# A change to a kernel

A Trainium2 kernel in raw Bass. Each change is traced through the code before it is run; then its result is given, and at the end why.

## The inputs

From the reference program:

~~~python
D_MODEL = 1024
BATCH = 1
SEQ = 1024
DEPTH = 2
DEC_BATCH = 8
DEC_SEQ = 1
PAST_LEN = 1024
PAGE_SIZE = 128
N_MIXERS = 2
N_ATTN_LAYERS = (DEPTH + N_MIXERS - 1) // N_MIXERS
N_RET_LAYERS = DEPTH // N_MIXERS
ATTN_HEAD_DIM = 64
ATTN_HEADS = D_MODEL // ATTN_HEAD_DIM
ATTN_KV_HEADS = 4
WINDOW = 128
ROPE_THETA = 10000.0
RET_KEY_DIM = 256
RET_HEADS = D_MODEL // RET_KEY_DIM
RET_VALUE_DIM = 2 * RET_KEY_DIM
RET_CHUNK = 128
D_FF = 256 * ((8 * D_MODEL // 3 + 255) // 256)
CONV_WIDTH = 3
LN_EPS = 1e-5
GN_EPS = 1e-5
DEEPNORM_ALPHA = (2.0 * DEPTH) ** 0.25
DEEPNORM_BETA = (8.0 * DEPTH) ** -0.25
kernel_name = 'swa_sink_retention_convffn_step'
_drawn_inputs = setup_inputs
def setup_inputs(seed: int = 0) -> dict:
    key = jax.random.key(seed)
    ks = jax.random.split(key, 20)
    def nrm(k, shape, scale):
        return jax.random.normal(k, shape, jnp.float32) * scale
    qkv_dim = (ATTN_HEADS + 2 * ATTN_KV_HEADS) * ATTN_HEAD_DIM
    ret_in_dim = 2 * RET_HEADS * RET_KEY_DIM + 2 * RET_HEADS * RET_VALUE_DIM
    return {
        'x_prompt': nrm(ks[0], (BATCH, SEQ, D_MODEL), 1.0),
        'x_sample': nrm(ks[1], (DEC_BATCH, DEC_SEQ, D_MODEL), 1.0),
        'cache_k_win': nrm(ks[2], (N_ATTN_LAYERS, DEC_BATCH, WINDOW, ATTN_KV_HEADS, ATTN_HEAD_DIM), 1.0),
        'cache_v_win': nrm(ks[3], (N_ATTN_LAYERS, DEC_BATCH, WINDOW, ATTN_KV_HEADS, ATTN_HEAD_DIM), 1.0),
        'state_ret': nrm(ks[4], (N_RET_LAYERS, DEC_BATCH, RET_HEADS, RET_KEY_DIM, RET_VALUE_DIM), 0.1),
        'state_conv': nrm(ks[5], (DEPTH, DEC_BATCH, CONV_WIDTH - 1, D_FF), 1.0),
        'attn_w_qkv': nrm(ks[6], (N_ATTN_LAYERS, D_MODEL, qkv_dim), D_MODEL ** -0.5),
        'attn_sinks': nrm(ks[7], (N_ATTN_LAYERS, ATTN_HEADS), 0.5),
        'attn_w_o': nrm(ks[8], (N_ATTN_LAYERS, ATTN_HEADS * ATTN_HEAD_DIM, D_MODEL), DEEPNORM_BETA * (ATTN_HEADS * ATTN_HEAD_DIM) ** -0.5),
        'ret_w_in': nrm(ks[9], (N_RET_LAYERS, D_MODEL, ret_in_dim), D_MODEL ** -0.5),
        'ret_w_o': nrm(ks[10], (N_RET_LAYERS, RET_HEADS * RET_VALUE_DIM, D_MODEL), DEEPNORM_BETA * (RET_HEADS * RET_VALUE_DIM) ** -0.5),
        'ffn_w_in': nrm(ks[11], (DEPTH, D_MODEL, 2 * D_FF), D_MODEL ** -0.5),
        'ffn_conv_w': nrm(ks[12], (DEPTH, CONV_WIDTH, D_FF), CONV_WIDTH ** -0.5),
        'ffn_conv_b': nrm(ks[13], (DEPTH, D_FF), 0.02),
        'ffn_w_out': nrm(ks[14], (DEPTH, D_FF, D_MODEL), DEEPNORM_BETA * D_FF ** -0.5),
        'ln_mix_g': 1.0 + nrm(ks[15], (DEPTH, D_MODEL), 0.02),
        'ln_mix_b': nrm(ks[16], (DEPTH, D_MODEL), 0.02),
        'ln_ffn_g': 1.0 + nrm(ks[17], (DEPTH, D_MODEL), 0.02),
        'ln_ffn_b': nrm(ks[18], (DEPTH, D_MODEL), 0.02),
    }
def setup_inputs(seed=0):
    import zlib
    import numpy as np
    out = dict(_drawn_inputs(seed))
    spreads = {}
    factors = {'attn_sinks': 46.471, 'ffn_conv_b': 8.0}
    for name, (base, spread) in spreads.items():
        noise = np.random.default_rng([zlib.crc32(name.encode()), seed]).standard_normal(out[name].shape)
        drawn = base * np.exp(spread * noise) if base else spread * noise
        out[name] = __import__('jax').numpy.asarray(drawn.astype(out[name].dtype))
    for name, factor in factors.items():
        out[name] = (out[name] * factor).astype(out[name].dtype)
    return out
~~~

## The kernel

This version passes the check below. Parts that the changes do not touch are left out, as marked.

~~~python
import math
import numpy as np
import concourse.bass as bass
from concourse import mybir
from contextlib import ExitStack
F32 = mybir.dt.float32
F32R = mybir.dt.float32r
ALU = mybir.AluOpType
ACT = mybir.ActivationFunctionType
AXX = mybir.AxisListType.X
P = 128
D = 1024
SEQ = 1024
NS = 8
TOK = SEQ + NS
KT = D // P
NCH = 3
CH = TOK // NCH
HD = 64
NG = 4
# ... lines 21 to 42 left out
def columns(c):
    return slice(c * CH, (c + 1) * CH)
def up_tiles(L):
    out = [(t, kind, ch) for ch in range(NCH) for t in range(BATCH) for kind in range(2)]
    return out + [(BATCH, kind, ch) for kind in range(2) for ch in range(NCH)]
def ret_jobs(h):
    if h == 0:
        return [(j, ch) for ch in range(NCH) for j in range(5)] + [(j, ch) for j in range(5, NT) for ch in range(NCH)]
    return ([(2 * p + e, ch) for p in range(2) for ch in range(NCH) for e in range(2)]
            + [(j, ch) for j in range(4, NT) for ch in range(NCH)])
def job_order():
    jobs = []
    for g in range(NG):
        jobs += [("qkv", g, b) for b in range(NB + 1)] + [("ao", g, q) for q in range(24)]
    def ffn(L):
        out = [("up", L, *t) for t in up_tiles(L)]
        for n in range(NBLK - 2):
            out += [("dn", L, n, q) for q in range(24)]
            out += [("up", L, t, kind, ch) for t in (2 * n + 4, 2 * n + 5) for kind in range(2) for ch in range(NCH)]
        return out + [("fin", L, q) for q in range(24)]
# ... lines 63 to 66 left out
    jobs += [("o3", 0, q) for q in range(24)]
# ... lines 68 to 70 left out
def slab_table():
    slot, last = [], []
    for g in range(NG):
        for j in range(5):
            slot.append(j)
            last.append(J["qkv", g, NB] if j < 3 else J["ao", g, 23])
    def ffn(L, perm):
# ... lines 78 to 85 left out
        ends += [J["fin", L, 23]] * 4
        for e in ends:
            slot.append(perm[(len(slot) - n0) % 6])
            last.append(e)
# ... lines 90 to 92 left out
    for h in range(RH):
        for j in range(NT):
            slot.append((0, 1, 2, 5, 3, 4)[j % 6] if h == 0 else j % 4)
            last.append(max(J["p", h, j, ch] for ch in range(NCH)))
    o0 = len(slot)
    for G in range(8):
        for j in range(2):
            slot.append((2 * G + j) % 4)
            last.append(J["o", G, 23] if G < 6 else J["o3", 0, 23])
    f1 = len(slot)
    ffn(1, (4, 5, 0, 1, 2, 3))
    return slot, last, f0, r0, o0, f1
# ... lines 105 to 130 left out
def up_index(L, t, ch):
    return L * FT * NCH + (ch * BATCH + t if t < BATCH else t * NCH + ch)
def evac_table():
    ev, adds, pairs, plain = {}, 0, 0, 0
    for key in JOBS:
        kind = key[0]
        if kind in ("ao", "dn", "fin", "o", "o3"):
            adds += 1
            ev[key] = ("yadd", adds)
# ... lines 140 to 149 left out
EV = evac_table()
def bank_table():
    bank, before, held = {}, {}, {}
    for n, key in enumerate(JOBS):
        kind = key[0]
        if kind == "qkv" or (kind == "ao" and key[1:] < (NG - 1, 16)):
            continue
        if kind == "ao":
# ... lines 158 to 163 left out
        elif kind == "fin":
# ... lines 165 to 173 left out
        before[key] = held.get(b)
# ... lines 175 to 177 left out
PAIRS = [(key[1], key[2] // 2, key[3]) for key in JOBS if key[0] == "p" and key[2] in (1, 3)]
def pair_job(n):
    h, pair, ch = PAIRS[n]
    return "p", h, 2 * pair + 1, ch
def cv_of(t, ch):
    return t if t < BATCH else ch
def rows_of_state(i):
    h, n = divmod(i, NB)
    return h * (NB - 1) + min(n, NB - 1)
def fillers():
    out = []
    for h in range(1, RH):
        jobs = [("p", h, j, ch) for j, ch in ret_jobs(h)]
        for n in range(NB):
            at = 36 * n // NB
            to = 36 * (n + 1) // NB
            part = jobs[at:to]
            out.append([part[0:1], part[1:2], part[2:3], part[3:4], part[4:]])
    jobs = [("o", G, q) for G in range(6) for q in range(24)]
    for n in range(NB):
        part = jobs[18 * n:18 * n + 18]
        out.append([part[0:4], part[4:8], part[8:12], part[12:15], part[15:18]])
    jobs = [("o3", 0, q) for q in range(8)]
    out.append([jobs[0:1], jobs[1:2], jobs[2:3], jobs[3:4], []])
    out.append([jobs[4:5], jobs[5:6], jobs[6:7], jobs[7:8], []])
# ... lines 203 to 209 stand in the diff
            "inv probs pt pt_hi pt_lo heads heads_hi heads_lo kv_out win_out s_sc s_scc "
            "s_tr s_mx s_ex s_p s_pt s_ptc s_o s_oh s_ol dchain").split()
RET_SEMS = ("m_in dec_in cq0 cq1 cv cg0 cg1 turned q_hi q_lo v_hi v_lo k_hi k_lo inner inn i_hi i_lo kv state out_ "
            "s_hi s_lo stats small root ga back ob ob_hi ob_lo oh_out ol_out st_in0 st_in1 st_out0 st_out1 decay outer "
            "x_in x_ing masks rows xv xv_out vb x_o x_stats x_small x_root x_ga x_back xo xo_hi xo_lo xoh_out xol_out "
            "s_out oin0 oin1 oin2 oin3 oin4 oin5").split()
def after(eng, sem, value):
    if value > 0:
        eng.wait_ge(sem, value)
def ln_bank(u):
    return (3, 4) if u == 0 else (6, 7)
def att_bank(g, q):
    if q < 16:
        return q % 2
    return (0, 1, 5)[q % 3] if g == NG - 1 else (0, 1, 3, 4)[q % 4]
def att_before(g, q):
    same = [r for r in range(q) if att_bank(g, r) == att_bank(g, q)]
    return same[-1] if same else None
PIECES = ((0, W), (W, 3 * W), (3 * W, 6 * W), (6 * W, TOK))
KR, VR = 3, 6
class Kit:
    pass
def build(nc, A):
    ctx = ExitStack()
    with ctx:
        K = Kit()
        K.A = A
        K.S = {n: ctx.enter_context(nc.semaphore(n)) for n in SEMS}
        K.T = {n: ctx.enter_context(nc.semaphore("a_" + n)) for n in ATT_SEMS}
        K.R = {n: ctx.enter_context(nc.semaphore("r_" + n)) for n in RET_SEMS}
        K.bank = [ctx.enter_context(nc.psum_tensor(f"bank{n}", [P, 512], F32)) for n in range(8)]
        def place(at):
            here = [at]
            def sb(name, shape, dt=F32):
                size = 4 * math.prod(shape[1:])
                t = nc.alloc_sbuf_tensor_at(name, shape, dt, offset=here[0], align_bytes=32)
                here[0] += (size + 31) // 32 * 32
                assert here[0] <= TOP, (name, here[0])
                return t
            return sb
        sb = place(BASE)
        K.raw = sb("raw", [P, RAW, SLAB])
        K.wh = sb("wh", [P, 6, SLAB], F32R)
        K.wl = sb("wl", [P, 6, SLAB], F32R)
        K.xh = sb("xh", [P, KT, TOK], F32R)
        K.xl = sb("xl", [P, KT, TOK], F32R)
        K.y = sb("y", [P, KT, TOK])
        K.ident = sb("ident", [P, P])
        K.ones = sb("ones", [P, P])
        K.gbs = sb("gbs", [P, 4, 2, KT])
        K.eps = sb("eps", [P, 1])
        K.taps = sb("taps", [P, FT * 4])
        K.past = sb("past", [P, FT, 2, NS])
        K.cout = sb("cout", [P, FT * 10])
        sb = place(REGION)
        K.ab = sb("f_ab", [P, 3, 2 + TOK])
# ... lines 266 to 273 stand in the diff
        K.a_vl = sb("a_vl", [P, VR, 2, HD], F32R)
        K.a_vf = sb("a_vf", [P, HD])
        K.a_vs2 = sb("a_vs2", [NS, 2, HD])
        K.a_qk = sb("a_qk", [P, 2, 384])
        K.a_prob = sb("a_prob", [P, GH, 2 * W])
        K.a_st = sb("a_st", [P, 8, GH])
        K.a_pth = sb("a_pth", [P, 2, GH * W], F32R)
        K.a_ptl = sb("a_ptl", [P, 2, GH * W], F32R)
        K.a_oh = sb("a_oh", [P, 2, TOK], F32R)
        K.a_ol = sb("a_ol", [P, 2, TOK], F32R)
        K.a_sq = sb("a_sq", [P, 3, NS])
        K.a_kc = sb("a_kc", [P, NS, W])
        K.a_vc = sb("a_vc", [P, NS, HD])
        K.a_ss = sb("a_ss", [P, 32])
        K.a_row = sb("a_row", [1, 32])
        K.a_sp = sb("a_sp", [32, W + 1])
        K.a_sst = sb("a_sst", [32, 8])
        K.a_spt = sb("a_spt", [P, 32])
        K.a_dg = sb("a_dg", [32, 32])
        K.a_pn = sb("a_pn", [NS, 32])
        K.mask = sb("mask", [P, 2 * W])
        K.sinkb = sb("sinkb", [P, NG * GH])
        K.sinkc = sb("sinkc", [32, NG])
        K.same = sb("same", [32, NS])
        K.a_sm = sb("a_sm", [P, GH, 2 * W])
        K.a_t1 = sb("a_t1", [P, 2, 320])
        K.a_t2 = sb("a_t2", [P, 2, 320])
        K.a_qh = sb("a_qh", [P, 256], F32R)
        K.a_ql = sb("a_ql", [P, 256], F32R)
        K.a_kh = sb("a_kh", [P, KR * W], F32R)
        K.a_kl = sb("a_kl", [P, KR * W], F32R)
        K.cosT = sb("cosT", [P, NB + 1, 32])
        K.sinT = sb("sinT", [P, NB + 1, 32])
        sb = place(REGION)
        K.cosR = sb("cosR", [P, TOK])
        K.sinR = sb("sinR", [P, TOK])
        K.prod = sb("p_prod", [P, 4, CH])
        K.rot = sb("p_rot", [P, 2, 2, CH])
        K.plain = sb("p_plain", [P, 2, CH])
        K.ob = sb("r_ob", [P, 4, W])
        K.obh = sb("r_obh", [P, 4, W], F32R)
        K.obl = sb("r_obl", [P, 4, W], F32R)
        K.ga = sb("r_ga", [P, RV])
        K.xv = sb("r_xv", [NS, RV])
        K.xo = sb("r_xo", [P, 4, NS])
        K.xoh = sb("r_xoh", [P, 4, NS], F32R)
        K.xol = sb("r_xol", [P, 4, NS], F32R)
        K.xs = sb("r_xs", [P, 2, NT, NS])
        K.st6 = sb("r_st6", [P, 6])
        K.st = sb("r_st", [P, 8])
        K.xst6 = sb("r_xst6", [NS, 6])
        K.xst = sb("r_xst", [NS, 8])
        K.dec = sb("r_dec", [P, 2, W + 5])
        K.state = sb("r_state", [P, 2, RV])
        K.s0 = sb("r_s0", [P, 2, 2, RV])
        K.vb = sb("r_vb", [P, RV])
        K.cxq = sb("r_cxq", [P, 2, 4, W])
        K.cxv = sb("r_cxv", [P, 4, W])
        K.cxg = sb("r_cxg", [P, 2, 4, W])
        K.kdh = sb("r_kdh", [P, RK], F32R)
        K.kdl = sb("r_kdl", [P, RK], F32R)
        K.inn = sb("r_inn", [P, W])
        K.ih = sb("r_ih", [P, W], F32R)
        K.il = sb("r_il", [P, W], F32R)
        K.qm = sb("r_qm", [P, 2, NS, NS])
        K.k16 = sb("r_k16", [P, 2, NS])
        K.m8 = sb("r_m8", [P, NS, NS])
        sb = place(BASE + 4 * SLAB * (RAW + 4))
        K.sh = sb("r_sh", [P, 2, RV], F32R)
        K.vh = sb("r_vh", [P, RV], F32R)
        K.qkh = sb("r_qkh", [P, 4, W], F32R)
        sb = place(BASE + 4 * SLAB * (RAW + 6 + 4))
        K.sl = sb("r_sl", [P, 2, RV], F32R)
        K.vl = sb("r_vl", [P, RV], F32R)
        K.qkl = sb("r_qkl", [P, 4, W], F32R)
# ... lines 349 to 364 left out
def wait_slab(eng, S, s):
    eng.wait_ge(S["lo_pool"] if LO_POOL[s] else S["lo_done"], LO_NTH[s])
def accumulate(pe, out, terms):
    n = len(terms)
    for k, (ah, al, bh, bl) in enumerate(terms):
        pe.matmul(out, ah, bh, start=(k == 0), stop=False)
        pe.matmul(out, ah, bl, start=False, stop=False)
        mm = pe.matmul(out, al, bh, start=False, stop=(k == n - 1))
    return mm
def tensor_engine(pe, K):
    S, T, R, bank = K.S, K.T, K.R, K.bank
    wh, wl, xh, xl, ident = K.wh, K.wl, K.xh, K.xl, K.ident
    def tile(s, k):
        kk = slice(k * P, (k + 1) * P)
        return wh[:, SLOT[s], kk], wl[:, SLOT[s], kk]
    def free(key):
        if BEFORE[key]:
            name, value = EV[BEFORE[key]]
            pe.wait_ge(S[name], value)
    def up_job(key, s, ch):
        free(key)
        c = columns(ch)
        accumulate(pe, bank[BANK[key]][:, 0:CH], [(*tile(s, k), xh[:, k, c], xl[:, k, c]) for k in range(KT)])\
            .then_inc(S["jobs"], 1)
    def mean(u):
# ... lines 390 to 401 stand in the diff
            m = P if b < NB else NS
            if b == 0:
                wait_slab(pe, S, 5 * g + 2)
                after(pe, S["yadd"], 24 * g)
            if g == 0:
                pe.wait_ge(S["x_lo"], 1 + sum((b + 1) * W > end for _, end in PIECES[:-1]))
            if b >= 2:
                pe.wait_ge(T["v_free"], NB * g + b - 1)
            o = bank[b % 2][0:m, 0:384].rearrange("m (a n) -> m a n", a=3)
            t = slice(b * W, b * W + m)
            terms = []
            for k in range(KT):
                kk = slice(k * P, (k + 1) * P)
                terms.append((xh[:, k, t], xl[:, k, t], wh[:, 0:3, kk], wl[:, 0:3, kk]))
            accumulate(pe, o, terms).then_inc(S["jobs"], 1)
        def turn(b):
            m = P if b < NB else NS
            pe.wait_ge(T["qk"], 2 * (NB + 1) * g + 2 * b + 2)
            if b >= 1:
                pe.wait_ge(T["t_lo"], (2 * NB + 1) * g + 2 * b)
            elif g == 0:
                pe.wait_ge(S["c_in"], 32)
            for j in range(3):
                t = pe.transpose(bank[2][:, j * P:j * P + m], K.a_qk[0:m, b % 2, j * P:(j + 1) * P], ident[0:m, 0:m])
            t.then_inc(T["back"], 1)
        def scores(b):
# ... lines 428 to 432 left out
            for h in range(GH):
                r = slice(HD * (h % 2), HD * (h % 2) + HD)
                q = slice(W * (h // 2), W * (h // 2) + W)
                for k0, at, n in pieces:
                    o = bank[3 + h % 2][:, (h // 2) * 256 + at:(h // 2) * 256 + at + n]
                    mm = accumulate(pe, o, [(K.a_qh[r, q], K.a_ql[r, q], K.a_kh[r, k0:k0 + n], K.a_kl[r, k0:k0 + n])])
            mm.then_inc(T["score"], 1)
        def turn_probs(b):
# ... lines 441 to 443 left out
            for t in range(0 if b else 1, 2):
                for h in range(GH):
                    mm = pe.transpose(bank[5 + t][:, h * W:(h + 1) * W], K.a_prob[:, h, t * W:(t + 1) * W], ident[:, :])
            mm.then_inc(T["pt"], 1)
# ... lines 448 to 456 left out
        def sample_scores():
# ... lines 458 to 464 left out
            for b in range(NS):
                for h in range(2):
                    r = slice(HD * h, HD * h + HD)
                    mm = pe.matmul(bank[3 + h][0:1, 32 + b * 4 + h:32 + b * 4 + 4:2], K.a_sq[r, 2, b:b + 1],
                                   K.a_sq[r, 0:2, b], start=True, stop=True)
            mm.then_inc(T["s_sc"], 1)
# ... lines 471 to 481 left out
        def sample_values():
            pe.wait_ge(T["s_ptc"], 2 * g + 2)
            for b in range(NS):
                for h in range(2):
                    o, q = bank[2][HD * h:HD * h + HD, b * 4 + h:b * 4 + 4:2], slice(b * 4 + h, b * 4 + 4, 2)
                    pe.matmul(o, K.a_vc[:, b, :], K.a_spt[:, q], start=True, stop=False)
                    mm = pe.matmul(o, K.a_vs2[:, h, :], K.a_pn[:, q], start=False, stop=True)
            mm.then_inc(T["s_o"], 1)
        def down(q0, q1):
            for q in range(q0, q1):
                ch, ft = divmod(q, KT)
# ... lines 493 to 495 left out
                if ft == 0:
                    pe.wait_ge(T["heads_lo"], NB * g + min(NB, ((ch + 1) * CH - 1) // W + 1))
                if q == 2 * KT:
                    pe.wait_ge(T["s_ol"], 2 * g + 2)
                if att_before(g, q) is not None:
                    pe.wait_ge(S["yadd"], 24 * g + att_before(g, q) + 1)
                out = bank[att_bank(g, q)][:, 0:CH]
                c, f = columns(ch), slice(ft * P, (ft + 1) * P)
# ... lines 504 to 526 left out
        if last:
# ... lines 528 to 530 left out
        if last:
# ... lines 532 to 543 left out
    def ffn_batch(L, u):
        for ch in range(NCH):
            pe.wait_ge(S["n_lo"], 2 * (u + ch) + 2)
# ... lines 547 to 555 left out
    def ffn_tile(L, t):
        for kind in range(2):
            for ch in range(NCH):
                ffn_up(L, t, kind, ch)
    def ffn_down(L, n):
# ... lines 561 to 563 left out
        pe.wait_ge(S["h_lo"], max(up_index(L, t, NCH - 1) for t in (2 * n, 2 * n + 1)) + 1)
        for q in range(24):
            key = ("dn", L, n, q)
            ft, ch = divmod(q, NCH)
            free(key)
            c, f = columns(ch), slice(ft * P, (ft + 1) * P)
            accumulate(pe, bank[BANK[key]][:, 0:CH],
                       [(wh[:, SLOT[s + k], f], wl[:, SLOT[s + k], f], K.hh[:, n % 2, k, c], K.hl[:, n % 2, k, c])
                        for k in range(2)]).then_inc(S["jobs"], 1)
    def ffn_last(L, q):
        ch, ft = divmod(q, KT)
        n = NBLK - 2
        key = ("fin", L, q)
# ... lines 577 to 579 left out
        if ft == 0:
            pe.wait_ge(S["h_lo"], up_index(L, FT - 1, ch) + 1)
        free(key)
        c, f = columns(ch), slice(ft * P, (ft + 1) * P)
        s = f_down(L, n)
        accumulate(pe, bank[BANK[key]][:, 0:CH],
                   [(wh[:, SLOT[s + k], f], wl[:, SLOT[s + k], f], K.hh[:, (n + k // 2) % 2, k % 2, c],
                     K.hl[:, (n + k // 2) % 2, k % 2, c]) for k in range(4)]).then_inc(S["jobs"], 1)
    def last_chunks(job, u):
        for ft in range(2):
            job(KT + ft)
        mean(u)
        for ft in range(2, 7):
            job(KT + ft)
        var(u)
        job(KT + 7)
        for ft in range(3):
            job(2 * KT + ft)
        mean(u + 1)
        for ft in range(3, KT):
            job(2 * KT + ft)
# ... lines 601 to 614 left out
    def ret_batch(u):
        for n, (j, ch) in enumerate(ret_jobs(0)):
            if n < 15 and j == 0:
                pe.wait_ge(S["n_lo"], 2 * (u + ch) + 2)
# ... lines 619 to 625 left out
    def ret_out(G, q):
        ch, ft = divmod(q, KT)
        key = ("o", G, q)
# ... lines 629 to 632 left out
        if ft == 0:
            o_loaded(G, ch)
        free(key)
        c, f = columns(ch), slice(ft * P, (ft + 1) * P)
        accumulate(pe, bank[BANK[key]][:, 0:CH],
                   [(wh[:, SLOT[s + k], f], wl[:, SLOT[s + k], f], xh[:, (2 * G + k) % KT, c], xl[:, (2 * G + k) % KT, c])
                    for k in range(2)]).then_inc(S["jobs"], 1)
    def ret_out_last(q):
        ch, ft = divmod(q, KT)
        key = ("o3", 0, q)
# ... lines 643 to 646 left out
        if ft == 0:
# ... lines 648 to 651 left out
        c, f = columns(ch), slice(ft * P, (ft + 1) * P)
        accumulate(pe, bank[BANK[key]][:, 0:CH],
# ... lines 654 to 659 left out
        for key in jobs:
# ... lines 661 to 667 left out
    def turn(i):
# ... lines 669 to 679 left out
        for j in range(4):
            mm = pe.transpose(turned[:, j * W:(j + 1) * W], K.cxv[:, j, :], ident[:, :])
        mm.then_inc(R["turned"], 1)
# ... lines 683 to 688 left out
    def back(i):
# ... lines 690 to 692 left out
        for j in range(4):
            mm = pe.transpose(turned[:, j * W:(j + 1) * W], K.ga[:, j * W:(j + 1) * W], ident[:, :])
        mm.then_inc(R["back"], 1)
# ... lines 696 to 701 left out
    def rows(h):
        pe.wait_ge(R["x_in"], 16 * h + 16)
        after(pe, R["ob"], NB * h)
        for j in range(4):
            mm = pe.transpose(turned[0:NS, j * W:(j + 1) * W], K.xs[:, h % 2, 4 + j, :], ident[:, :])
        mm.then_inc(R["rows"], 1)
# ... lines 708 to 716 left out
    def sample_out(i):
# ... lines 718 to 722 left out
        for j in range(2):
            mm = pe.matmul(xB[0:NS, :], K.qm[:, j, b, :], K.s0[:, i % 2, j, :], start=(b == 0 and j == 0),
                           stop=(b == NS - 1 and j == 1))
        mm.then_inc(R["x_o"], 1)
    def sample_back(h):
        pe.wait_ge(R["x_ga"], h + 1)
        pe.wait_ge(R["ob"], min(NB * (h + 1) + 1, NI))
        for j in range(4):
            mm = pe.transpose(turned[:, j * NS:(j + 1) * NS], K.xv[:, j * W:(j + 1) * W], ident[0:NS, 0:NS])
        mm.then_inc(R["x_back"], 1)
# ... lines 733 to 758 left out
    for g in range(NG):
        attention(g)
    ffn(0, 0)
    ret_batch(3)
    for i in range(NI + 2):
        period(i)
    last_chunks(ret_out_last, 6)
    ffn(1, 6)
    var(10)
    mean(11)
    var(11)
def scalar_engine(act, K):
    A, S, T, R, bank = K.A, K.S, K.T, K.R, K.bank
    xh, y = K.xh, K.y
    split = [0]
    def split_hi(s):
        act.wait_ge(S[f"raw_in{s % RAW}"], 16 * (s // RAW) + 16)
        after(act, S["jobs"], DUE[s])
        if s == S_F1:
            act.wait_ge(R["out_"], NI)
        act.activation(K.wh[:, SLOT[s], :], K.raw[:, s % RAW, :], ACT.Copy).then_inc(S["hi_done"], 1)
    def split_next(n):
        for s in range(split[0], split[0] + n):
            split_hi(s)
        split[0] += n
    def split_upto(job):
        while split[0] < N_SLABS and DUE[split[0]] <= job:
            split_next(1)
# ... lines 787 to 793 stand in the diff
        act.wait_ge(S["n_var"], u + 1)
        act.activation(b[:, 0:CH], b[:, 0:CH], ACT.Sqrt, bias=K.eps[:, 0:1]).then_inc(S["n_std"], 1)
    def normal(u, half):
        c, L = columns(u % NCH), u // NCH
        act.wait_ge(S["n_scaled"], 2 * u + half + 1)
        for k in range(4 * half, 4 * half + 4):
            a = act.activation(y[:, k, c], y[:, k, c], ACT.Identity, bias=K.gbs[:, L, 1, k:k + 1], scale=K.gbs[:, L, 0, k:k + 1])
        a.then_inc(S["n_x"], 1)
        if L < LN_1FFN:
            act.wait_ge(S["n_x"], 2 * u + half + 1)
            act.activation(xh[:, 4 * half:4 * half + 4, c], y[:, 4 * half:4 * half + 4, c], ACT.Copy).then_inc(S["n_hi"], 1)
    def attention(g):
        last = g == NG - 1
        def v_hi(b):
            act.wait_ge(S["jobs"], J["qkv", g, b])
            if b < NB:
                after(act, T["heads"], NB * g + max(b - 4, 0))
                act.activation(K.a_vh[:, b % VR, :, :], bank[b % 2][:, 320:384].rearrange("m (a n) -> m a n", a=1)
                               .to_broadcast([P, 2, HD]), ACT.Copy).then_inc(T["v_hi"], 1)
            if b == NB - 1:
                after(act, T["kv_out"], 64 * g)
                act.activation(K.a_vf[:, :], bank[b % 2][:, 320:384], ACT.Copy).then_inc(T["v_fp"], 1)
            if b == NB:
                after(act, T["s_o"], g)
                act.activation(K.a_vs2[:, :, :], bank[b % 2][0:NS, 320:384].rearrange("m (a n) -> m a n", a=1)
                               .to_broadcast([NS, 2, HD]), ACT.Copy).then_inc(T["v_fp"], 1)
# ... lines 820 to 839 left out
        def heads_hi(b):
            act.wait_ge(T["heads"], NB * g + b + 1)
            if b == 0 and g:
                act.wait_ge(S["jobs"], J["ao", g - 1, 23])
# ... lines 844 to 875 left out
        if last:
# ... lines 877 to 882 left out
        if last:
            squares(0)
        else:
            act.wait_ge(S["jobs"], J["ao", g, 23])
            split_next(2)
    def a_in(L, t, ch):
# ... lines 889 to 892 left out
        act.activation(K.ab[:, t % 3, 2 + ch * CH:2 + (ch + 1) * CH], bank[BANK["up", L, t, 0, ch]][:, 0:CH], ACT.Copy)\
# ... lines 894 to 898 left out
    def h_hi(L, t, ch):
# ... lines 900 to 904 left out
        act.activation(K.hh[:, t // 2 % 2, t % 2, columns(ch)], K.cv[:, cv_of(t, ch), :], ACT.Copy).then_inc(S["h_hi"], 1)
    def ffn(L, u):
        if L == 0:
            act.wait_ge(T["kv_out"], 64 * NG)
# ... lines 909 to 927 left out
        for ch in (1, 2):
# ... lines 929 to 939 left out
    def ffn_tile(L, t):
# ... lines 941 to 947 left out
        for ch in range(NCH):
# ... lines 949 to 956 left out
    def rotated_out(n):
        h, pair, ch = PAIRS[n]
        act.wait_ge(S["rot"], 2 * n + 2)
        row = NT * h + 2 * pair
        act.dma_start(A["scr"][row:row + 2].rearrange("a p n -> p a n")[:, :, columns(ch)], K.rot[:, n % 2, :, :])\
            .then_inc(S[f"out_r{n % 2}"], 16)
    def plain_out(h, j, ch):
        key = ("p", h, j, ch)
        n = EV[key][1] - 1
        act.wait_ge(S["jobs"], J[key])
        after(act, S[f"out_p{n % 2}"], 16 * (n // 2))
        act.activation(K.plain[:, n % 2, :], bank[BANK[key]][:, 0:CH], ACT.Copy if j < 8 else ACT.Silu).then_inc(S["plain"], 1)
        act.wait_ge(S["plain"], n + 1)
        act.dma_start(A["scr"][NT * h + j][:, columns(ch)], K.plain[:, n % 2, :]).then_inc(S[f"out_p{n % 2}"], 16)
# ... lines 971 to 986 left out
        for j, ch in jobs[0:5]:
# ... lines 988 to 991 left out
        for j, ch in jobs[5:15]:
            project(0, j, ch)
        split_upto(J["p", 0, 4, 2])
        for j, ch in jobs[15:]:
# ... lines 996 to 1062 left out
        for key in jobs:
# ... lines 1064 to 1105 left out
    act.dma_start(K.ones[:, :], A["ones"]).then_inc(S["c_in"], 16)
# ... lines 1107 to 1113 left out
    for g in range(NG):
# ... lines 1115 to 1137 left out
def vector_engine(dve, K):
    S, T, R, bank = K.S, K.T, K.R, K.bank
    xh, xl, y, ident = K.xh, K.xl, K.y, K.ident
    split = [0]
    def split_lo(s):
        dve.wait_ge(S["hi_done"], s + 1)
        dve.tensor_tensor(K.wl[:, SLOT[s], :], K.raw[:, s % RAW, :], K.wh[:, SLOT[s], :].bitcast(F32), ALU.subtract)\
           .then_inc(S["lo_done"], 1)
    def split_upto(job):
        while split[0] < N_SLABS and DUE[split[0]] <= job:
            if not LO_POOL[split[0]]:
                split_lo(split[0])
            split[0] += 1
    def add(key):
        kind = key[0]
        if kind in ("ao", "fin", "o", "o3"):
            ch, ft = divmod(key[-1], KT)
        else:
            ft, ch = divmod(key[-1], NCH)
        b = att_bank(*key[1:]) if kind == "ao" else BANK[key]
        t = y[:, ft, columns(ch)]
        dve.wait_ge(S["jobs"], J[key])
        if kind == "ao" and key[1] == 0 or kind == "dn" and key[2] == 0 or kind == "o" and key[1] == 0:
            dve.scalar_tensor_tensor(t, t, ALPHA, bank[b][:, 0:CH], ALU.mult, ALU.add).then_inc(S["yadd"], 1)
        else:
# ... lines 1163 to 1181 stand in the diff
        dve.reciprocal(b[:, 0:CH], b[:, 0:CH]).then_inc(S["n_inv"], 1)
    def scale(u):
        b, c = bank[ln_bank(u)[1]], columns(u % NCH)
        dve.wait_ge(S["n_inv"], u + 1)
        for half in range(2):
            k = slice(4 * half, 4 * half + 4)
            dve.tensor_tensor(y[:, k, c], y[:, k, c], b[:, 0:CH].rearrange("p (a n) -> p a n", a=1).to_broadcast([P, 4, CH]),
                              ALU.mult).then_inc(S["n_scaled"], 1)
    def normal_lo(u):
        c = columns(u % NCH)
        for half in range(2):
            k = slice(4 * half, 4 * half + 4)
            dve.wait_ge(S["n_hi"], 2 * u + half + 1)
            dve.tensor_tensor(xl[:, k, c], y[:, k, c], xh[:, k, c].bitcast(F32), ALU.subtract).then_inc(S["n_lo"], 1)
    def attention(g):
        last = g == NG - 1
        def rope(b):
            m = P if b < NB else NS
            if b < NB:
                dve.wait_ge(T["v_hi"], NB * g + b + 1)
            if b >= NB - 1:
                dve.wait_ge(T["v_fp"], 2 * g + b - NB + 2)
            after(dve, T["qk"], 2 * (NB + 1) * g + (2 * (b - 1) if b >= 2 else 0))
            src = bank[b % 2][0:m, 0:320].rearrange("m (h a n) -> m h a n", h=5, a=2)
            a1 = K.a_t1[0:m, b % 2, :].rearrange("m (h a n) -> m h a n", h=5, a=2)
# ... lines 1207 to 1228 left out
        def shift(b):
# ... lines 1230 to 1233 left out
            for h in range(GH):
                dve.tensor_tensor_reduce(out=K.a_sm[:, h, k0:], in0=bank[3 + h % 2][:, (h // 2) * 256 + k0:(h // 2) * 256 + 256],
                                         in1=K.mask[:, k0:], scale=HD ** -0.5, scalar=LN_BIG, op0=ALU.add,
# ... lines 1237 to 1243 left out
        def inverse(b):
            dve.wait_ge(T["expd"], NB * g + b + 1)
            after(dve, T["probs"], NB * g + b)
            dve.tensor_tensor(K.a_st[:, 6, :], K.a_st[:, 4, :], K.a_st[:, 5, :], ALU.add).then_inc(T["small2"], 1)
# ... lines 1248 to 1267 left out
        def sample_shift():
            sst, skc = K.a_sst, K.sinkc[:, g:g + 1]
            dve.wait_ge(T["s_tr"], g + 1)
            dve.reduce_max(sst[:, 0:1], bank[2][0:32, 0:W + 1], AXX).then_inc(T["dchain"], 1)
# ... lines 1272 to 1276 left out
        def sample_probs():
            sst = K.a_sst
            dve.wait_ge(T["s_ex"], g + 1)
            dve.tensor_tensor(sst[:, 6:7], sst[:, 4:5], sst[:, 5:6], ALU.add).then_inc(T["dchain"], 1)
# ... lines 1281 to 1291 left out
            dve.wait_ge(T["s_oh"], 2 * g + 2)
            for h in range(2):
                r = slice(HD * h, HD * h + HD)
                dve.tensor_tensor(K.a_ol[r, :, SEQ:TOK], bank[2][r, 0:32].rearrange("p (b j h) -> p j h b", j=2, h=2)[:, :, h, :],
                                  K.a_oh[r, :, SEQ:TOK].bitcast(F32), ALU.subtract).then_inc(T["s_ol"], 1)
        def add_y(q0, q1):
            for q in range(q0, q1):
                add(("ao", g, q))
        for t in range(NB + 2):
            if t >= 3:
                inverse(t - 3)
            if t <= NB:
                rope(t)
            if t >= 1:
                t_lo(t - 1)
            if t >= 2:
                shift(t - 2)
            if t >= 3:
                pt_lo(t - 3)
            if t >= 4:
                heads_lo(t - 4)
        add_y(0, 4)
        inverse(NB - 1)
        sample_copy()
        add_y(4, 6)
        heads_lo(NB - 2)
# ... lines 1318 to 1325 stand in the diff
        sample_probs_copy()
        if last:
            centre(0)
        add_y(12, 14)
        sample_heads_lo()
# ... lines 1331 to 1337 stand in the diff
            add_y(18, 20)
            centre(1)
            add_y(20, 22)
# ... lines 1341 to 1347 stand in the diff
        n, i = L * FT + t, up_index(L, t, ch)
        a, v = K.ab[:, t % 3, :], K.cv[:, cv_of(t, ch), :]
        c0, m = ch * CH, CH if ch < NCH - 1 else CH - NS
        def tap(q):
            return K.taps[:, 4 * t + q:4 * t + q + 1]
        if (t, ch) == (0, 0):
            dve.wait_ge(S["border"], L + 1)
        dve.wait_ge(S["a_in"], i + 1)
        after(dve, S["h_lo"], i - 2)
        x = dve.tensor_scalar(v[:, 0:m], a[:, c0:c0 + m], tap(0), tap(3), ALU.mult, ALU.add)
        if m < CH:
            x = dve.tensor_scalar(v[:, m:CH], K.past[:, t, 0, :], tap(0), tap(3), ALU.mult, ALU.add)
        x.then_inc(S["conv"], 1)
        dve.wait_ge(S["conv"], 3 * i + 1)
        x = dve.scalar_tensor_tensor(v[:, 0:m], a[:, c0 + 1:c0 + 1 + m], tap(1), v[:, 0:m], ALU.mult, ALU.add)
        if m < CH:
            x = dve.scalar_tensor_tensor(v[:, m:CH], K.past[:, t, 1, :], tap(1), v[:, m:CH], ALU.mult, ALU.add)
        x.then_inc(S["conv"], 1)
        dve.wait_ge(S["conv"], 3 * i + 2)
        dve.scalar_tensor_tensor(v[:, :], a[:, c0 + 2:c0 + 2 + CH], tap(2), v[:, :], ALU.mult, ALU.add).then_inc(S["conv"], 1)
        if ch == NCH - 1:
            dve.tensor_copy(K.cout[:, 10 * t:10 * t + 10], a[:, SEQ:TOK + 2]).then_inc(S["keep"], 1)
    def gate(L, t, ch):
        i = up_index(L, t, ch)
        v = K.cv[:, cv_of(t, ch), :]
        dve.wait_ge(S["silu"], i + 1)
        dve.wait_ge(S["jobs"], J["up", L, t, 1, ch])
        dve.tensor_tensor(v, v, bank[BANK["up", L, t, 1, ch]][:, 0:CH], ALU.mult).then_inc(S["gate"], 1)
    def ffn_tile(L, t):
# ... lines 1377 to 1380 left out
        for ch in range(NCH):
            gate(L, t, ch)
        split_upto(J["up", L, t, 1, 2])
    def ffn(L, u):
# ... lines 1385 to 1394 left out
        gate(L, 1, 0)
        inverse_root(u + 2)
        scale(u + 2)
        gate(L, 2, 0)
        conv(L, 0, 1)
        normal_lo(u + 2)
        gate(L, 0, 1)
        conv(L, 1, 1)
        gate(L, 1, 1)
        conv(L, 2, 1)
        gate(L, 2, 1)
        conv(L, 0, 2)
        conv(L, 1, 2)
        gate(L, 0, 2)
        conv(L, 2, 2)
        gate(L, 1, 2)
        gate(L, 2, 2)
        split_upto(J["up", L, 2, 1, 2])
        ffn_tile(L, BATCH)
        for n in range(NBLK - 2):
            for q in range(24):
                add(("dn", L, n, q))
            ffn_tile(L, 2 * n + 4)
            ffn_tile(L, 2 * n + 5)
        for ft in range(KT):
# ... lines 1420 to 1426 stand in the diff
        for ft in (2, 3, 4):
            add(key(KT + ft))
        sum2(u)
        for ft in (5, 6):
            add(key(KT + ft))
# ... lines 1432 to 1438 stand in the diff
            normal_lo(u)
        centre(u + 1)
# ... lines 1441 to 1447 stand in the diff
        c = columns(ch)
        dve.wait_ge(S["jobs"], J[pair_job(n)])
        after(dve, S["rot"], 2 * n)
        for m, (x, t) in enumerate(((even, K.cosR), (odd, K.sinR), (odd, K.cosR), (even, K.sinR))):
            dve.tensor_tensor(K.prod[:, m, :], x, t[:, c], ALU.mult).then_inc(S["prod"], 1)
    rotated = [0]
    def project(h, j, ch):
        if j in (1, 3):
            rotate(rotated[0])
            rotated[0] += 1
    def ret_batch(u):
        jobs = ret_jobs(0)
        dve.wait_ge(S["p_in"], 32)
        inverse_root(u + 1)
        scale(u + 1)
        centre(u + 2)
        project(0, *jobs[1])
        normal_lo(u + 1)
        sum2(u + 2)
        project(0, *jobs[3])
        inverse_root(u + 2)
        scale(u + 2)
        project(0, *jobs[6])
        normal_lo(u + 2)
        project(0, *jobs[8])
# ... lines 1473 to 1475 left out
        for j, ch in jobs[15:]:
# ... lines 1477 to 1499 left out
    def update(i, j):
# ... lines 1501 to 1503 left out
        if n:
            dve.scalar_tensor_tensor(K.state[:, j, :], K.state[:, j, :], K.dec[:, h % 2, W + 3:W + 4], bank[5][:, :],
                                     ALU.mult, ALU.add).then_inc(R["state"], 1)
# ... lines 1507 to 1509 left out
    def outer(i):
        dve.wait_ge(R["decay"], i + 1)
        dve.wait_ge(R["vb"], 16 * i + 16)
        for j in range(2):
            dve.scalar_tensor_tensor(K.s0[:, i % 2, j, :], K.vb[:, :], K.k16[:, j, i % NB:i % NB + 1], K.s0[:, i % 2, j, :],
                                     ALU.mult, ALU.add).then_inc(R["outer"], 1)
# ... lines 1516 to 1524 left out
    def norm(i):
# ... lines 1526 to 1531 left out
        dve.tensor_scalar(K.st[:, 2:3], K.st[:, 1:2], d[:, W + 1:W + 2], EPS, ALU.mult, ALU.add).then_inc(R["small"], 1)
# ... lines 1533 to 1541 left out
    def sample_norm(h):
# ... lines 1543 to 1547 left out
        dve.tensor_scalar(K.xst[:, 2:3], K.xst[:, 1:2], EPS, None, ALU.add).then_inc(R["x_small"], 1)
# ... lines 1549 to 1564 left out
    def fill(jobs):
        for key in jobs:
            if key[0] == "p":
                project(*key[1:])
            else:
                add(key)
# ... lines 1571 to 1607 left out
    for n, (at, to) in enumerate(PIECES):
        dve.wait_ge(S["x_hi"], n + 1)
        dve.tensor_tensor(xl[:, :, at:to], y[:, :, at:to], xh[:, :, at:to].bitcast(F32), ALU.subtract).then_inc(S["x_lo"], 1)
        if n == 0:
            for s in range(3):
                split_lo(s)
    for s in range(3, 5):
        split_lo(s)
    split[0] = 26
    dve.wait_ge(T["table_in"], 16 * 6)
    for g in range(NG):
# ... lines 1619 to 1623 left out
    last_chunks(lambda q: ("o3", 0, q), 6)
# ... lines 1625 to 1631 left out
def pool_engine(pool, K):
    S, T, R = K.S, K.T, K.R
    def split_lo(s):
        pool.wait_ge(S["hi_done"], s + 1)
        pool.tensor_tensor(K.wl[:, SLOT[s], :], K.raw[:, s % RAW, :], K.wh[:, SLOT[s], :].bitcast(F32), ALU.subtract)\
            .then_inc(S["lo_pool"], 1)
    def attention(g):
        def add_rope(b):
            m = P if b < NB else NS
            pool.wait_ge(T["rope_t"], (NB + 1) * g + b + 1)
            after(pool, T["back"], (NB + 1) * g + max(b - 1, 0))
            if b == 0 or b == 1:
                after(pool, T["kv_out"], 64 * g)
            pool.tensor_tensor(K.a_qk[0:m, b % 2, 0:256], K.a_t1[0:m, b % 2, 0:256], K.a_t2[0:m, b % 2, 0:256],
                               ALU.add).then_inc(T["qk"], 1)
            def twice(t):
                return t[0:m, b % 2, 256:320].rearrange("m (a n) -> m a n", a=1).to_broadcast([m, 2, HD])
            pool.tensor_tensor(K.a_qk[0:m, b % 2, 256:384].rearrange("m (a n) -> m a n", a=2), twice(K.a_t1), twice(K.a_t2),
                               ALU.add).then_inc(T["qk"], 1)
        def probs(b):
            pool.wait_ge(T["inv"], NB * g + b + 1)
            k0 = 0 if b else W
            pool.tensor_tensor(K.a_prob[:, :, k0:], K.a_prob[:, :, k0:],
                               K.a_st[:, 7, :].rearrange("p (h a) -> p h a", a=1).to_broadcast([P, GH, 2 * W - k0]),
                               ALU.mult).then_inc(T["probs"], 1)
        for t in range(NB + 3):
            if t >= 3:
                probs(t - 3)
            if t <= NB:
# ... lines 1661 to 1666 stand in the diff
        pool.wait_ge(S["h_hi"], up_index(L, t, ch) + 1)
        pool.tensor_tensor(K.hl[:, t // 2 % 2, t % 2, columns(ch)], v, k.bitcast(F32), ALU.subtract).then_inc(S["h_lo"], 1)
    def border(L):
        pool.wait_ge(S["n_lo"], 12 * L + 2)
        if L == 0:
            pool.wait_ge(T["kv_out"], 64 * NG)
        pool.memset(K.ab[:, :, 0:2], 0.0).then_inc(S["border"], 1)
    def ffn(L):
        for ch in range(NCH):
            for t in range(BATCH):
                h_lo(L, t, ch)
        for t in range(BATCH, FT):
            for ch in range(NCH):
                h_lo(L, t, ch)
    def rotate(n):
        pool.wait_ge(S["prod"], 4 * n + 4)
        after(pool, S[f"out_r{n % 2}"], 16 * (n // 2))
        pool.tensor_tensor(K.rot[:, n % 2, 0, :], K.prod[:, 0, :], K.prod[:, 1, :], ALU.subtract).then_inc(S["rot"], 1)
        pool.tensor_tensor(K.rot[:, n % 2, 1, :], K.prod[:, 2, :], K.prod[:, 3, :], ALU.add).then_inc(S["rot"], 1)
    rotated = [0]
    def fill(jobs):
        for key in jobs:
            if key[0] == "p" and key[2] in (1, 3):
                rotate(rotated[0])
                rotated[0] += 1
    def queries_lo(i):
        pool.wait_ge(R["q_hi"], i + 1)
        pool.tensor_tensor(K.qkl[:, :, :], K.cxq[:, i % 2, :, :], K.qkh[:, :, :].bitcast(F32), ALU.subtract).then_inc(R["q_lo"], 1)
    def state_lo(i):
        pool.wait_ge(R["s_hi"], rows_of_state(i) + 1)
        pool.tensor_tensor(K.sl[:, :, :], K.state[:, :, :], K.sh[:, :, :].bitcast(F32), ALU.subtract).then_inc(R["s_lo"], 1)
    def gated_lo(i):
        pool.wait_ge(R["ob_hi"], i + 1)
        after(pool, R["ol_out"], 16 * i)
        pool.tensor_tensor(K.obl[:, :, :], K.ob[:, :, :], K.obh[:, :, :].bitcast(F32), ALU.subtract).then_inc(R["ob_lo"], 1)
    def period(i):
        n = i % NB
        fill(FILL[i][0])
        if 1 <= i <= NI:
            gated_lo(i - 1)
        fill(FILL[i][1] + FILL[i][2] + FILL[i][3])
        if i < NI and n < NB - 1:
            state_lo(i)
        if i + 1 < NI:
            queries_lo(i + 1)
        fill(FILL[i][4])
    pool.memset(K.eps[:, :], EPS).then_inc(S["e_in"], 1)
    for g in range(NG):
        attention(g)
# ... lines 1716 to 1721 stand in the diff
        fill([("p", 0, j, ch)])
# ... lines 1723 to 1732 stand in the diff
    A, S, T, R = K.A, K.S, K.T, K.R
    loaded = [0]
    def slabs_to(n):
        for s in range(loaded[0], min(n, N_SLABS)):
            if s >= RAW:
                wait_slab(sp, S, s - RAW)
            sp.dma_start(K.raw[:, s % RAW, :], A["w"][s]).then_inc(S[f"raw_in{s % RAW}"], 16)
        loaded[0] = max(loaded[0], n)
    def ffn_tables(L):
        sp.dma_start(K.taps[:, :], A["taps"][L]).then_inc(S["f_in"], 16)
        sp.dma_start(K.past[:, :, :, :], A["past"][L]).then_inc(S["f_in"], 16)
    def ffn_rows_out(L):
        sp.wait_ge(S["keep"], FT * (L + 1))
        sp.wait_ge(S["conv"], 3 * FT * NCH * (L + 1))
        sp.dma_start(A["conv_rows"][L], K.cout[:, :]).then_inc(S["f_out"], 16)
        sp.dma_start(A["conv_past"][L], K.past[:, :, 1, :]).then_inc(S["f_out"], 16)
        sp.wait_ge(S["f_out"], 32 * (L + 1))
    def caches(g):
        after(sp, T["s_o"], g)
        kcg = A["kcache"][g]
        sp.dma_start(K.a_kc[0:HD, :, :], kcg).then_inc(T["cache_in"], 16)
        sp.dma_start(K.a_kc[HD:P, :, :], kcg).then_inc(T["cache_in"], 16)
        sp.dma_start(K.a_vc[:, :, :], A["vcache"][g]).then_inc(T["cache_in"], 16)
    def chunk(h, part, n):
        return A["scr"][NT * h + 4 * part:NT * h + 4 * part + 4].rearrange("a p n -> p a n")[:, :, n * W:(n + 1) * W]
# ... lines 1758 to 1800 left out
    def heads(T0, n, ch):
        c, k = columns(ch), T0 % KT
# ... lines 1803 to 1813 left out
    def period(i):
        h, n = divmod(i, NB)
        live = i < NI
        if i == 24:
            heads_written(8, 1)
            sp.wait_ge(S["jobs"], J["p", 3, 11, 2])
            for ch in range(NCH):
# ... lines 1821 to 1832 left out
        if i == 24:
            for ch in range(NCH):
                heads_landed(ch, 1)
                heads(2, 2, ch)
        if i == 25:
            for ch in range(NCH):
# ... lines 1839 to 1841 left out
        if i == 27:
            heads_written(24, 3)
            sp.wait_ge(S["jobs"], J["o", 1, 23])
            for ch in range(NCH):
# ... lines 1846 to 1863 left out
    for g in range(NG):
        caches(g)
        slabs_to(5 * g + (10 if g < NG - 1 else 13))
# ... lines 1867 to 1875 left out
    sp.wait_ge(S["h_lo"], FT * NCH)
# ... lines 1877 to 1879 left out
    sp.wait_ge(S["n_lo"], 12)
# ... lines 1881 to 1893 left out
    for u in range(9, 12):
        for half in range(2):
            c, k = columns(u - 9), slice(4 * half, 4 * half + 4)
            sp.wait_ge(S["n_x"], 2 * u + half + 1)
            sp.dma_start(A["y"][:, k, c], K.y[:, k, c]).then_inc(S["y_out"], 16)
    sp.wait_ge(S["y_out"], 16 * 2 * NCH)
    sp.wait_ge(T["win_out"], 32)
def tables():
# ... lines 1902 to 1927 left out
    return {
        "ident": np.eye(P, dtype=f), "ones": np.full((P, P), 1.0 / D, f),
# ... lines 1930 to 1934 left out
def kernel(**inputs):
# ... lines 1936 to 1943 left out
    for g in range(NG):
# ... lines 1945 to 1971 left out
    ins = {
# ... lines 1973 to 1979 left out
        "sinkc": np.tile(a["attn_sinks"][0].reshape(NG, GH).T, (NS, 1)),
# ... lines 1981 to 1988 left out
    outs = {
        "y": (P, KT, TOK), "kwin_p": (W, NG, HD), "vwin_p": (W, NG, HD), "kwin_s": (NS, W, NG, HD),
        "vwin_s": (NS, W, NG, HD), "state_p": (RH, P, 2, RV), "state_s": (NS, RH, P, 2, RV),
# ... lines 1992 to 2013 left out
~~~

## The check

Each version is built for the chip and then run in the instruction-level simulator with its race detector on. The run must end, and the outputs must be finite and agree with the reference within bounds. A version can fail by a data race, a semaphore race, a deadlock, NaN or inf, wrong values, a read of memory that it has not written, or a refusal by the build. The simulator fills memory that was never written with NaN and refuses most reads of bytes that still belong to an earlier tile.

## Change 1, to the kernel above

~~~diff
--- before.py
+++ after.py
@@ -203,7 +203,7 @@
     return out
 FILL = fillers()
 SEMS = ("raw_in0 raw_in1 raw_in2 hi_done lo_pool lo_done jobs x_in0 x_in1 x_in2 x_in3 c_in e_in g_in x_hi x_lo yadd "
-        "n_sum n_mean n_cent n_sq n_sum2 n_var n_std n_inv n_scaled n_x n_hi n_lo y_out "
+        "n_sum n_acc n_mean n_half n_cent n_sq n_sum2 n_var n_std n_inv n_scaled n_x n_hi n_lo y_out "
         "f_in border a_in conv keep silu gate h_hi h_lo f_out "
         "p_in prod rot plain out_r0 out_r1 out_p0 out_p1").split()
 ATT_SEMS = ("table_in cache_in rope_t v_hi v_fp v_free qk back t_hi t_lo score shifted small small2 expd "
@@ -266,8 +266,7 @@
         K.cv = sb("f_cv", [P, 3, CH])
         K.hh = sb("f_hh", [P, 2, 2, TOK], F32R)
         K.hl = sb("f_hl", [P, 2, 2, TOK], F32R)
-        K.ms1 = sb("n_ms1", [P, CH])
-        K.ms2 = sb("n_ms2", [P, CH])
+        K.ms = sb("n_ms", [P, CH])
         K.sq = sb("n_sq", [P, KT, CH])
         sb = place(REGION)
         K.a_vh = sb("a_vh", [P, VR, 2, HD], F32R)
@@ -390,12 +389,14 @@
         b = bank[ln_bank(u)[0]]
         pe.wait_ge(S["n_sum"], u + 1)
         after(pe, S["n_cent"], u)
-        pe.matmul(b[:, 0:CH], K.ones[:, :], K.ms1[:, :], start=True, stop=True).then_inc(S["n_mean"], 1)
+        pe.matmul(b[:, 0:CH], K.ones[:, :], K.ms[:, :], start=True, stop=True).then_inc(S["n_mean"], 1)
     def var(u):
         b = bank[ln_bank(u)[1]]
         pe.wait_ge(S["n_sum2"], u + 1)
         after(pe, S["n_scaled"], 2 * u)
-        pe.matmul(b[:, 0:CH], K.ones[:, :], K.ms2[:, :], start=True, stop=True).then_inc(S["n_var"], 1)
+        for k in range(2):
+            mm = pe.matmul(b[:, 0:CH], K.ones[:, :], K.sq[:, k, :], start=(k == 0), stop=(k == 1))
+        mm.then_inc(S["n_var"], 1)
     def attention(g):
         last = g == NG - 1
         def project(b):
@@ -787,7 +788,7 @@
     def squares(u):
         c = columns(u % NCH)
         act.wait_ge(S["n_cent"], u + 1)
-        after(act, S["n_sum2"], u)
+        after(act, S["n_var"], u)
         act.activation(K.sq[:, :, :], y[:, :, c], ACT.Square).then_inc(S["n_sq"], 1)
     def root(u):
         b = bank[ln_bank(u)[1]]
@@ -1163,19 +1164,16 @@
             dve.tensor_tensor(t, bank[b][:, 0:CH], t, ALU.add).then_inc(S["yadd"], 1)
     def every(t):
         return t.rearrange("p (a n) -> p a n", a=1).to_broadcast([P, KT, CH])
-    def sum1(u, added):
-        c = columns(u % NCH)
-        dve.wait_ge(S["yadd"], added)
-        after(dve, S["n_mean"], u)
-        dve.reduce_sum(K.ms1[:, :], y[:, :, c].rearrange("p k n -> p n k"), AXX).then_inc(S["n_sum"], 1)
     def centre(u):
         c = columns(u % NCH)
         dve.wait_ge(S["n_mean"], u + 1)
         dve.tensor_tensor(y[:, :, c], y[:, :, c], every(bank[ln_bank(u)[0]][:, 0:CH]), ALU.subtract).then_inc(S["n_cent"], 1)
     def sum2(u):
+        sq = K.sq
         dve.wait_ge(S["n_sq"], u + 1)
-        after(dve, S["n_var"], u)
-        dve.reduce_sum(K.ms2[:, :], K.sq[:, :, :].rearrange("p k n -> p n k"), AXX).then_inc(S["n_sum2"], 1)
+        dve.tensor_tensor(sq[:, 0:4, :], sq[:, 0:4, :], sq[:, 4:8, :], ALU.add).then_inc(S["n_half"], 1)
+        dve.wait_ge(S["n_half"], u + 1)
+        dve.tensor_tensor(sq[:, 0:2, :], sq[:, 0:2, :], sq[:, 2:4, :], ALU.add).then_inc(S["n_sum2"], 1)
     def inverse_root(u):
         b = bank[ln_bank(u)[1]]
         dve.wait_ge(S["n_std"], u + 1)
@@ -1318,8 +1316,6 @@
         add_y(6, 8)
         pt_lo(NB - 1)
         sample_shift()
-        if last:
-            sum1(0, EV["ao", g, 7][1])
         add_y(8, 12)
         sample_probs()
         heads_lo(NB - 1)
@@ -1331,7 +1327,6 @@
         add_y(14, 16)
         if last:
             sum2(0)
-            sum1(1, EV["ao", g, 15][1])
             add_y(16, 18)
             inverse_root(0)
             scale(0)
@@ -1341,7 +1336,6 @@
             normal_lo(0)
             add_y(22, 24)
             sum2(1)
-            sum1(2, EV["ao", g, 23][1])
         else:
             add_y(16, 24)
     def conv(L, t, ch):
@@ -1420,7 +1414,6 @@
             add(("fin", L, ft))
         last_chunks(lambda q: ("fin", L, q), u + 3)
     def last_chunks(key, u):
-        sum1(u, EV[key(KT - 1)][1])
         add(key(KT))
         add(key(KT + 1))
         centre(u)
@@ -1432,7 +1425,6 @@
         inverse_root(u)
         scale(u)
         add(key(KT + 7))
-        sum1(u + 1, EV[key(2 * KT - 1)][1])
         add(key(2 * KT))
         add(key(2 * KT + 1))
         if u < 9:
@@ -1441,7 +1433,6 @@
         for ft in range(2, KT):
             add(key(2 * KT + ft))
         sum2(u + 1)
-        sum1(u + 2, EV[key(3 * KT - 1)][1])
     def rotate(n):
         h, pair, ch = PAIRS[n]
         even, odd = (bank[BANK["p", h, 2 * pair + e, ch]][:, 0:CH] for e in range(2))
@@ -1661,6 +1652,24 @@
                 add_rope(t)
         for s in range(5 * g + 5, 5 * g + 10):
             split_lo(s)
+        if g == NG - 1:
+            sums(lambda q: ("ao", g, q), 0)
+    def sums(key, u):
+        for ch in range(NCH):
+            c = columns(ch)
+            for ft in range(1, KT):
+                i = (KT - 1) * (u + ch) + ft
+                pool.wait_ge(S["yadd"], EV[key(KT * ch + ft)][1])
+                if ft == 1:
+                    after(pool, S["n_mean"], u + ch)
+                    x = pool.tensor_tensor(K.ms[:, :], K.y[:, 0, c], K.y[:, 1, c], ALU.add)
+                else:
+                    pool.wait_ge(S["n_acc"], i - 1)
+                    x = pool.tensor_tensor(K.ms[:, :], K.ms[:, :], K.y[:, ft, c], ALU.add)
+                x.then_inc(S["n_acc"], 1)
+                if ft == KT - 1:
+                    pool.wait_ge(S["n_acc"], i)
+                    pool.sem_inc(S["n_sum"], 1)
     def h_lo(L, t, ch):
         v = K.cv[:, cv_of(t, ch), :]
         k = K.hh[:, t // 2 % 2, t % 2, columns(ch)]
@@ -1716,6 +1725,7 @@
     split_lo(25)
     border(0)
     ffn(0)
+    sums(lambda q: ("fin", 0, q), 3)
     for s in range(S_R + 2, S_R + 6):
         split_lo(s)
     for j, ch in ret_jobs(0):
@@ -1723,10 +1733,12 @@
     queries_lo(0)
     for i in range(NI + 2):
         period(i)
+    sums(lambda q: ("o3", 0, q), 6)
     border(1)
     for s in range(S_F1 + 2, S_F1 + 6):
         split_lo(s)
     ffn(1)
+    sums(lambda q: ("fin", 1, q), 9)
 def due_by(job):
     return sum(d <= job for d in DUE)
 def sync_engine(sp, K):
~~~

### Trace

1. Hunks in order.
- SEMS gains `n_acc` and `n_half`.
- `n_ms1` and `n_ms2` become one `n_ms`, so `n_sq` moves down 1376 bytes.
- `mean` reads `K.ms`. `var` becomes two accumulating matmuls over `K.sq[:, 0:2]`.
- `squares` waits on `n_var` in place of `n_sum2`.
- `sum1` leaves the vector engine, with its calls in `attention`, in the `ffn` tail and in `last_chunks`. `sum2` folds `sq` in place in two adds.
- Pool gains `sums`, called at the end of `attention(NG - 1)`, after `ffn(0)`, after the periods, and after `ffn(1)`.

2. Space. The region shrinks by 1376 bytes, so no space sum is needed, but the overlaps move. `f_ab` takes 12416, `cv` 4128, `hh` and `hl` 16512 each, so `ms` spans 49568..50944 and `sq` 50944..61952. Attention layout: the buffers up to `same` end at 47520, `a_sm` spans 47520..51616, `a_t1` runs to 54176, `a_t2` to 56736, `a_kl` ends at 61856 and `cosT` starts there. `ms` therefore lies inside `a_sm`, and `sq` covers the tail of `a_sm` through the first 96 bytes of `cosT`.

3. Does Pool's first write of `ms` hit `a_sm` while it is in use? The first add waits for `yadd` of ("ao", 3, 1), that is 24*3+2 = 74. The vector engine issues that add in `add_y(0, 4)`, before `inverse(NB - 1)`, so this wait alone does not cover `expd` of b = 7. Pool has already run `probs(7)` in its loop, however, with `pool.wait_ge(T["inv"], NB * g + b + 1)` = 32. The function `inverse(7)` begins with `dve.wait_ge(T["expd"], ...)` = 32. The line that increments `inv` is left out, but by its value it belongs to that step. On that reading, the `probs` wait orders the write.

4. `sums` counting. For u=0, ch=0, ft=1: i=1, `yadd` 74, `ms = y0 + y1`, `n_acc` becomes 1. For ft=2: i=2, the wait is `n_acc` 1. For ft=7: i=7, the wait is 6, then `n_acc` 7, then `sem_inc(n_sum)`. For ch=1, ft=1: i=8, with `n_mean` ≥ 1, so PE has read `ms`. The last trip overall is u=9, ch=2, ft=7: i = 7*11+7 = 84. A sequencer-side increment does not imply that earlier engine work is complete (the Trainium skill's PSUM page says so of a nop), but `pool.wait_ge(S["n_acc"], i)` stands in front of it. Both semaphores have Pool as their only incrementer. Operands are all SBUF, so Pool may read them. Counting is sound.

5. `sum2` and `var`. Add 1 writes planes 0..3 from 0..3 and 4..7. `n_half` is waited at u+1. Add 2 writes planes 0..1 from 0..1 and 2..3. PE then sums planes 0 and 1 with `start` on the first matmul and `stop` on the second, in one bank. The total covers all eight planes. `squares(u)` overwrites `sq` only after `n_var` ≥ u, and `n_var` rides on the second matmul. For u=0 `after` issues no wait, and the earlier users of those bytes are the attention buffers. No value fault appears.

6. Position of `sums` on Pool. Pool is one queue in program order. In `attention(3)` the lines before the call are:
`for s in range(5 * g + 5, 5 * g + 10): split_lo(s)`, so s = 20..24.
Each begins `pool.wait_ge(S["hi_done"], s + 1)`, so `sums` starts only after `hi_done` ≥ 25. Question: can the scalar engine reach `split_hi(24)` before it needs anything that comes from `sums`?

7. Slots of slabs 20..24. In `slab_table` each attention group uses slots 0..4. For g=3, j=0..2 end at `J["qkv", g, NB]` and j=3,4 end at `J["ao", g, 23]`. The FFN slabs take `perm[(len(slot) - n0) % 6]`. With n0 = 20, slabs 20..25 take the six entries of the first perm. That perm is in a left-out line; the printed one for layer 1 is a permutation of six slots, and `wh` has six slots. Five distinct slots out of six must include slot 3 or slot 4. So at least one of slabs 20..24 replaces a slab whose last reader is ("ao", 3, 23).

8. `split_hi` has `after(act, S["jobs"], DUE[s])`. The DUE table is left out, but overwriting slot 3 or 4 earlier would destroy weights that ("ao", 3, 23) still reads, so the passing code's DUE for that slab cannot lie before it. The printed branch agrees: for g < 3, ACT runs `act.wait_ge(S["jobs"], J["ao", g, 23])` and then `split_next(2)`, exactly for the two slabs of slots 3 and 4. For the last group this branch is replaced by `squares(0)`.

Hence `hi_done` cannot reach 25 before job ("ao", 3, 23) has completed.

9. Can job 23 complete without `sums`? On the vector engine the last group's order is `add_y(8, 12)`, `sample_probs()`, `heads_lo(NB - 1)`, `sample_probs_copy()`, `centre(0)`, `add_y(12, 14)`. `centre(0)` has `dve.wait_ge(S["n_mean"], u + 1)` = 1. `n_mean` comes from PE's `mean(0)`, which waits `n_sum` ≥ 1, and `n_sum` is now incremented only by Pool's `sums`. Add q=12 is therefore behind `sums`.

On PE, `att_bank(3, 14)` = 0 and `att_before(3, 14)` = 12, so job 14 waits `yadd` ≥ 72+13 = 85, which is the add of q=12. Job 23 follows job 14 on the same queue. The exact place of `mean(0)` on PE is left out, but the cycle does not depend on it: placed before job 14 it blocks by itself, and placed later it is never reached.

10. The cycle: Pool `split_lo` of the slab in slot 3 or 4 waits for ACT; ACT's split waits for job ("ao", 3, 23); PE stops at job 14 or earlier for the add of q=12; the vector engine stops in `centre(0)` for `n_mean`; PE's `mean(0)` waits `n_sum`; Pool's `sums` is behind `split_lo`. In the earlier version `sum1(0, ...)` ran on the vector engine itself, after the add of q=7, and needed nothing of Pool's splits of slabs 20..24. The move broke that independence. If ACT issues `squares(0)` before that split, as the printed branch suggests, its `n_cent` wait closes a second loop.

11. The remaining calls, briefly. `sums` for "fin", 0 follows `ffn(0)` on Pool, whose `h_lo` tiles end before the last adds. The calls for "o3" and "fin", 1 follow the periods and `ffn(1)`. None is reached.

12. Weighing. Counts, values and overlaps close. The one fault is the wait cycle of step 10, which does not depend on timing. It rests on the DUE of a slab in slot 3 or 4, which the reuse of the slot forces. The forecast is a hang during attention group 3, with the vector engine in `centre(0)`, before any FFN work.

Verdict before the run: it deadlocks (chance of passing: 4 in 100).

### Result

The version deadlocked.

~~~text
DeadlockException: Deadlock detected!
simulate(): machine quiescent with 57 timeline(s) still parked — deadlock:
  core 0 I-22309: parked on SemWait { wait: SyncWait { sync_type: semaphore, id: 183, ant_name: Some("a_s_o"), wait_mode: sem_ge_imm, wait_value: Some(4), wait_reg: None }, receive_overhead_ns: 8 }
  core 0 I-225: parked on SemWait { wait: SyncWait { sync_type: semaphore, id: 104, ant_name: Some("lo_pool"), wait_mode: sem_ge_imm, wait_value: Some(20), wait_reg: None }, receive_overhead_ns: 0 }
  core 0 I-26638: parked on SemWait { wait: SyncWait { sync_type: semaphore, id: 119, ant_name: Some("n_mean"), wait_mode: sem_ge_imm, wait_value: Some(1), wait_reg: None }, receive_overhead_ns: 7 }
[cut]
~~~

## Trying a fix

Step 10 found this cycle. The vector engine's `centre(0)` is parked on `n_mean` 1. The wait for `lo_pool` 20 is sync's for slab 24, Pool's twentieth split, so slabs 20 to 23 are split. `sums` must run between slabs 23 and 24. The message is cut.

~~~diff
--- before.py
+++ after.py
@@ -1652,7 +1652,7 @@
                 add_rope(t)
         for s in range(5 * g + 5, 5 * g + 10):
+            if g == NG - 1 and s == 5 * g + 9:
+                sums(lambda q: ("ao", g, q), 0)
             split_lo(s)
-        if g == NG - 1:
-            sums(lambda q: ("ao", g, q), 0)
     def sums(key, u):
         for ch in range(NCH):
~~~

`sums` then needs only `yadd` up to 96 and `n_mean` up to 2, neither behind slab 24. Putting it before slab 20 could starve the raw slot of slab 23. The calls for fin and o3 already precede splits whose slots are freed by job 23 of their phase. Counts and space do not change. The risk is a fault hidden behind the hang, such as ACT's `n_var` wait in `squares` or a buffer overlap in left-out code. Chance of passing: 84 in 100.

The patched version passed the check.

The run confirms the cure; it was not run on a chip. The reading of `lo_pool` 20 rests on the left-out `LO_NTH`. "`sums` must run between slabs 23 and 24" is too strong: chunk 0 needs `yadd` only up to 80, which `add_y(6, 8)` supplies before `centre(0)`, so it could precede slab 23. The patch keeps the whole change; slab 24's split on Pool now also waits behind `yadd` 96. No other printed place needs mending. Of the calls that the try names, the one for ("fin", 1) precedes no split, and the freed slots after the one for ("fin", 0) rest on the left-out perm.

## Why change 1 failed

An in-order queue makes its printed order a dependence: what stands behind a wait inherits everything that the wait needs. The rule comes from the code's waits. Before the change `sum1` ran on the vector engine, whose place in the last group waited for nothing of Pool's slab 24, so Pool could stay parked at `hi_done` 25 until job ("ao", 3, 23) was done. A chip would hang too: the queues issue in order, and the Trainium skill's page Debugging Trainium Hangs names unsatisfiable semaphore waits as a cause of hangs (not run).

The trace in hindsight. The forecast was right. Steps 6 and 9 decided it. One detail is false: step 1 lists a `sum1` call in the `ffn` tail, but the diff removes three calls in `attention` and three in `last_chunks`, and none in `ffn` itself; the forecast does not rest on it. The recounted values 74, 84, 85, 32 and 61952 hold. Steps 7 and 8 rested on the left-out perm and DUE, and step 3 on the unprinted `inv` increment; step 9 left the unseen place of `mean(0)` open and rightly did not depend on it. The message shows `a_s_o` 4 parked, likely ACT, so ACT probably stopped before the job wait that step 10 names; the trace's alternative, `squares(0)` first, is not shown either. The patched version keeps the layout, the counting and the folded `sum2`, so the questions of steps 2 to 5 brought no failure there.

To carry over. When a step moves to another engine's in-order queue, list every wait already ahead of it there, and follow each to its producer to see whether that producer needs, directly or through other queues, the moved step's own result.
